# A change to a kernel

A Trainium2 kernel in raw Bass. Each change is traced through the code before it is run; then its result is given, and at the end why.

## The inputs

From the reference program:

~~~python
D_MODEL = 1024
BATCH = 1
SEQ = 128
DEPTH = 2
DEC_BATCH = 1
DEC_SEQ = 512
PAST_LEN = 128
GRID_W = 64
MIX_WIDTH = D_MODEL
CONV_CH = D_MODEL // 4
HYENA_CH = D_MODEL // 4
FOURIER_CH = D_MODEL // 4
HEAD_DIM = 64
N_Q_HEADS = (D_MODEL // 4) // HEAD_DIM
N_KV_HEADS = N_Q_HEADS // 2
Q_PER_KV = N_Q_HEADS // N_KV_HEADS
ATT_CH = N_Q_HEADS * HEAD_DIM
IN_COLS = 2 * CONV_CH + 3 * HYENA_CH + FOURIER_CH + (N_Q_HEADS + 2 * N_KV_HEADS) * HEAD_DIM
CONV_WIDTH = 31
SHORT_WIDTH = 3
HYENA_ORDER = 2
HYENA_EMB = 33
HYENA_FFN = 64
HYENA_DECAY_TARGET = 1e-2
HYENA_FAST_PCT = 0.3
HYENA_SLOW_PCT = 1.5
HYENA_SHIFT = 0.05
WINDOW = 128
ATT_BLOCK = 128
ROPE_BASE = 10000.0
N_GROUPS = 4
EXPERTS_PER_GROUP = 8
N_EXPERTS = N_GROUPS * EXPERTS_PER_GROUP
TOP_K = 2
D_EXPERT = 256
MOE_BLOCK = 256
N_MOD = 6
EPS = 1e-6
NEG_INF = -1e30
kernel_name = "hybrid_prefix_diffusion_trunk_step"
~~~

The reference program's inputs, by name, type and shape:

~~~text
x_prompt: float32 [1, 128, 1024]
x_sample: float32 [1, 512, 1024]
cache_k: float32 [1, 2, 128, 2, 64]
cache_v: float32 [1, 2, 128, 2, 64]
c: float32 [1, 1024]
c_ctx: float32 [1024]
ada_w: float32 [2, 1024, 6144]
ada_b: float32 [2, 6144]
norm1_g: float32 [2, 1024]
norm2_g: float32 [2, 1024]
w_in: float32 [2, 1024, 2048]
conv_dw_w: float32 [2, 31, 256]
conv_dw_b: float32 [2, 256]
conv_ln_g: float32 [2, 256]
conv_ln_b: float32 [2, 256]
hy_short_w: float32 [2, 3, 768]
hy_short_b: float32 [2, 768]
hy_fw1: float32 [2, 33, 64]
hy_fb1: float32 [2, 64]
hy_freq1: float32 [2, 64]
hy_fw2: float32 [2, 64, 64]
hy_fb2: float32 [2, 64]
hy_freq2: float32 [2, 64]
hy_fw3: float32 [2, 64, 1024]
hy_fb3: float32 [2, 1024]
hy_d: float32 [2, 2, 256]
attn_sink: float32 [2, 4]
w_out: float32 [2, 1024, 1024]
router_coarse_w: float32 [2, 1024, 4]
router_coarse_b: float32 [2, 4]
router_fine_w: float32 [2, 1024, 32]
router_fine_b: float32 [2, 32]
exp_gate: float32 [2, 32, 1024, 256]
exp_up: float32 [2, 32, 1024, 256]
exp_down: float32 [2, 32, 256, 1024]
norm_f_g: float32 [1024]
~~~

## The kernel

This version passes the check below. Parts that the changes do not touch are left out, as marked.

~~~python
import numpy as np
import concourse.bass as bass
from concourse import mybir
from contextlib import ExitStack
F32 = mybir.dt.float32
I32 = mybir.dt.int32
U32 = mybir.dt.uint32
ALU = mybir.AluOpType
ACT = mybir.ActivationFunctionType
AX = mybir.AxisListType
P = 128
D = 1024
# ... lines 13 to 15 left out
NT = T // P
DEPTH = 2
# ... lines 18 to 24 left out
NG, EPG, NE, FE = 4, 8, 32, 256
TOPK = 2
SLOTS = 2
# ... lines 28 to 30 left out
BR = 64
HALF = D // 2
NTHR = -(-T // BR)
NOVER = (T * TOPK - 1) // BR
NBLK = -(-(NE + NOVER) // SLOTS) * SLOTS
NSTAT = NE - 2 * SLOTS
# ... lines 37 to 89 left out
def trunk(nc, io, out):
    ctx = ExitStack()
    with ctx:
        def sem(name):
            return ctx.enter_context(nc.semaphore(name))
        def sb(name, shape, dt=F32):
            return ctx.enter_context(nc.sbuf_tensor(name, shape, dt))
        def at(base, off, *dims):
            n = int(np.prod(dims))
            v = base[:, off:off + n]
            if len(dims) == 1:
                return v
            names = "abcde"[:len(dims)]
            return v.rearrange("p (" + " ".join(names) + ") -> p " + " ".join(names),
                               **{x: d for x, d in zip(names[1:], dims[1:])})
        X = sb("X", [P, NT, D])
# ... lines 106 to 146 left out
        wgt_ = sb("wgt", [P, 2, NT])
        wgt = [wgt_[:, q, :] for q in range(2)]
        work = sb("work", [P, 8192])
        hflat = hT[:, :, :].rearrange("p k t -> p (k t)")
        yflat = yT[:, :, :].rearrange("p k t -> p (k t)")
# ... lines 152 to 179 left out
        feo = at(yflat, 0, 2, 2, 2, CH)
        fA = at(yflat, 2560, 2, 2, T)
        fm = at(yflat, 0, 2, T)
# ... lines 183 to 189 left out
        evod = [at(b, 2560, NT, 2, CH) for b in (yflat, hflat)]
        knew = at(yflat, 0, 2, NT, CH)
# ... lines 192 to 195 left out
        adarow = at(work, 7168, HALF)
        nbrow = [at(work, 5760 + l * P, P)[0:8 * KC, :] for l in range(DEPTH)]
        xn = [at(work, 2048, D), at(work, 6144, D)]
# ... lines 199 to 205 stand in the diff
        sg = at(work, 6144, SLOTS, FE)
        hid = at(work, 6656, SLOTS, FE)
        he = at(work, 7168, SLOTS, 2, BR)
        ycomb = [at(work, 2 * D * t, TOPK, D) for t in range(NT - 1)] + [at(yflat, 0, TOPK, D)]
        nfb = at(hflat, 2 * UNIT, D)
# ... lines 211 to 214 left out
        R = [0]
        def rt(*dims):
            o = R[0]
            R[0] += int(np.prod(dims))
            return at(yflat, o, *dims)
        ohs = at(work, 6144, 2 * NT, P)
        lg = at(work, 7680, NT, 36)
        ebt = at(work, 2 * D, NE, NE)
        R[0] = 0
# ... lines 224 to 232 left out
        gexp = kept(NT, NG)
# ... lines 234 to 239 left out
        before = kept(NT + 1, NE)
        assert R[0] <= 1120, R
        R[0] = 0
        gsum = rt(NT)
        ediff = rt(NT)
        emx = rt(NT)
        eden = rt(NT)
        ohr = rt(2 * NT, NE)
        over = rt(NE)
        cum = rt(NE)
        exc = rt(NE)
        thr = rt(NTHR)
        selr = rt(2, NT)
        sele = rt(2, NT)
        flo = rt(2, NT)
# ... lines 255 to 260 stand in the diff
        assert R[0] <= 3072, R
        ebi = sb("ebi", [P, NBLK], I32)
# ... lines 263 to 268 stand in the diff
        G_dram = nc.dram_tensor("g_scratch", (DEPTH, 2, 2, 2, HALF), F32, kind="Internal").ap()
        H_dram = nc.dram_tensor("h_scratch", (T, D), F32, kind="Internal").ap()
        K_dram = nc.dram_tensor("k_scratch", (2 * DEPTH, P, 2 * NT * CH), F32, kind="Internal").ap()
        Y_dram = nc.dram_tensor("y_scratch", (T * TOPK, D), F32, kind="Internal").ap()
# ... lines 273 to 290 left out
        dchain = sem("dchain")
# ... lines 292 to 358 left out
        gate_out = sem("gate_out")
        gate_in = sem("gate_in")
        wo_mm = sem("wo_mm")
        x_mid = sem("x_mid")
        hs_mm = sem("hs_mm")
        hs_ev = sem("hs_ev")
# ... lines 365 to 367 left out
        ro_exp = sem("ro_exp")
# ... lines 369 to 371 left out
        ro_tab = sem("ro_tab")
        ro_1h = sem("ro_1h")
# ... lines 374 to 379 stand in the diff
        xt_mm = sem("xt_mm")
        xe_ok = sem("xe_ok")
# ... lines 382 to 386 left out
        y_mm = sem("y_mm")
        ye_ok = sem("ye_ok")
# ... lines 389 to 391 left out
        d_yout = [sem(f"d_yout{s}") for s in range(SLOTS)]
        d_ic = sem("d_ic")
        d_xt = sem("d_xt")
        d_xe = sem("d_xe")
        d_g = sem("d_g")
        d_sg = sem("d_sg")
        d_hm = sem("d_hm")
        d_ht = sem("d_ht")
# ... lines 400 to 412 stand in the diff
        y_fin = sem("y_fin")
        per_layer = {s.num: n for s, n in (
# ... lines 415 to 421 left out
            (at_t, 20), (at_te, 20), (at_pv, 5), (at_o, 20), (yd_ok, 5),
            (hy_lay, 3), (hy_phase, 2), (hy_sine, 2), (hy_f, 10), (hy_raw, 10), (hy_abs, 10), (hy_eo, 10), (hy_norm, 2),
# ... lines 424 to 436 stand in the diff
        def wbuf(j, *dims):
            return at(ring[:, j % 4, :], 0, *dims)
        def w_count(l, j):
            return 16 * (2 + 3 * l + j // 4) + 16 * ((j % 4 == 3) * l + (j == OUT_U + 3)) + l * 32 * uses(0, gu_units, j % 4, NSTAT)
# ... lines 441 to 453 left out
        def dn_count(l, n):
            q = dn_slot(l, n)
            earlier = 16 * l * uses(0, dn_units, q, NSTAT) if q < SLOTS else 16 * apos.count(4)
# ... lines 457 to 476 left out
        def filter_parameters(eng, l):
            for dst, src in (
# ... lines 479 to 487 left out
                eng.dma_start(dst, src).then_inc(fpar_in, 16)
        @block.sync
        def _(sp):
# ... lines 491 to 512 left out
            def out_unit(l, j):
# ... lines 514 to 517 left out
                if j == 3:
                    w = io["w_out"][l][3 * CH:4 * CH, :].rearrange("(g r d) n -> g d r n", g=2, r=2)
                    for g in range(2):
                        sp.dma_start(wbuf(OUT_U + j, 2, D)[g * HD:(g + 1) * HD], w[g]).then_inc(w_full[j % 4], 16)
                    return
                w = io["w_out"][l].rearrange("(i p) n -> p i n", p=P)
                sp.dma_start(wbuf(OUT_U + j, 2, D), w[:, 2 * j:2 * j + 2, :]).then_inc(w_full[j % 4], 16)
# ... lines 525 to 531 left out
                    sp.dma_start(qkrot[32 * b:32 * b + 32, :, :], qkraw[32 * (b ^ 1):32 * (b ^ 1) + 32, :, 0:LS]).then_inc(at_rot, 16)
            def gates_out(l):
                sp.wait_ge(mods_ok, nth(l, mods_ok, 8))
# ... lines 535 to 542 stand in the diff
            sp.dma_start(X[:, 0:4, :], io["x_sample"][0].rearrange("(t p) d -> p t d", p=P)).then_inc(x_in, 16)
            sp.dma_start(X[:, 4, :], io["x_prompt"][0]).then_inc(x_in, 16)
            for dst, name in ((win, "win"), (fwd_s, "fwd_s"), (fwd_p, "fwd_p")):
                table(dst, name, win_in)
            for p in range(8):
                ada_piece(p)
            for l in range(DEPTH):
                if l == 0:
                    in_unit(l, 0)
                    in_unit(l, 1)
                    for dst, name in ((mix_p, "mix_p"), (mix_c, "mix_c"), (mix_s, "mix_s")):
                        table(dst, name, tab_in)
# ... lines 555 to 559 left out
                if l == 0:
                    for dst, name in ((rope, "rope"), (inv_p, "inv_p"), (iota, "iota")):
                        table(dst, name, tab_in)
# ... lines 563 to 589 left out
                if l == 0:
                    for p in range(27, 33):
# ... lines 592 to 598 stand in the diff
                        ada_piece(p)
                def gate_up_in(n, e, done):
# ... lines 601 to 605 left out
                def gate_up_next(n):
                    gate_up_in(n, l * NE + n, gu_sem(l, n) if n < NSTAT else d_wg[n % SLOTS])
                def down_next(n):
                    down_in(n, l * NE + n, dn_sem(l, n) if n < NSTAT else d_wd[n % SLOTS])
# ... lines 610 to 617 left out
                sp.wait_ge(wo_mm, nth(l, wo_mm, 10))
                gate_up_next(0)
                down_next(0)
# ... lines 621 to 627 stand in the diff
                for n in range(NSTAT + SLOTS - ahead_d):
                    if n + ahead_d == NSTAT and l > 0:
                        sp.wait_ge(over_clear, l)
                    if n + ahead_g < NSTAT + SLOTS:
                        sp.wait_ge(g_mm, nth(l, g_mm, n + 1))
                        gate_up_next(n + ahead_g)
                    sp.wait_ge(y_mm, nth(l, y_mm, n + 1))
                    down_next(n + ahead_d)
                sp.wait_ge(ro_tab, l + 1)
                turns = sp.value_load(nturn[0:1, 0:1], min_val=SLOTS, max_val=(NBLK - NSTAT) // SLOTS)
                with sp.Fori(1, turns) as j:
                    for s in range(SLOTS):
                        e = sp.value_load(ebi[0:1, bass.ds(j * SLOTS + (s + NSTAT), 1)], min_val=0, max_val=NE - 1)
                        sp.wait_ge(d_g, j * SLOTS + (s - 1))
                        gate_up_in(NSTAT + s, l * NE + e, d_wg[s])
                        sp.wait_ge(d_y, j * SLOTS + (s - 1))
# ... lines 644 to 654 stand in the diff
                if l + 1 < DEPTH:
                    in_unit(l + 1, 0)
                    in_unit(l + 1, 1)
                if l + 1 < DEPTH:
                    sp.wait_ge(over_done, 4 * (l + 1))
                    sp.sem_clear(over_range)
                    sp.sem_inc(over_clear)
            for t in range(NT):
                sp.wait_ge(y_fin, t + 1)
                dst = out["y_sample"][0, t * P:(t + 1) * P, :] if t < 4 else out["y_prompt"][0]
                sp.dma_start(dst, X[:, t, :]).then_inc(out_st, 16)
# ... lines 666 to 668 left out
        def _(pool):
            def parameters(l):
                for dst, src in (
# ... lines 672 to 683 left out
                    pool.dma_start(dst, src).then_inc(par_in, 16)
# ... lines 685 to 708 left out
            for l in range(DEPTH):
                for r0, name in ((0, "ada_b"), (6 * KC, "norm1_g"), (7 * KC, "norm2_g")):
                    src = io[name][l].rearrange("(r p) -> r p", p=P)
                    pool.dma_start(nbrow[l][r0:r0 + src.shape[0], :], src).then_inc(cond_in, 16)
# ... lines 713 to 729 left out
            for l in range(DEPTH):
# ... lines 731 to 762 left out
                for n in range(NSTAT):
# ... lines 764 to 769 left out
                    pool.wait_ge(ye_ok, nth(l, ye_ok, n + 1))
# ... lines 771 to 776 left out
                turns = pool.value_load(nturn[0:1, 0:1], min_val=SLOTS, max_val=(NBLK - NSTAT) // SLOTS)
                with pool.Fori(0, turns) as j:
                    for s in range(SLOTS):
                        pool.wait_ge(d_xg[s], j * 16 + 16)
                        pool.sem_inc(nop)
                        pool.wait_ge(d_yout[s], j * 16 + 16)
                        pool.sem_inc(nop)
                        pool.tensor_copy(icol[:, s, 0:1], tabs[:, 0, bass.ds(j * SLOTS + (SLOTS + s + NSTAT), 1)])
                        pool.tensor_copy(icol[:, s, 1:2], tabs[:, 1, bass.ds(j * SLOTS + (s + NSTAT), 1)]).then_inc(d_ic, 1)
                        pool.wait_ge(d_ic, j * SLOTS + (s + 1))
                        pool.sem_inc(nop)
                        pool.wait_ge(d_xt, j * SLOTS + (s + 1))
                        pool.sem_inc(nop)
                        gather_rows(s, icol[:, s, 0:1], d_xg[s])
                        pool.wait_ge(d_ye, j * SLOTS + (s + 2))
                        pool.sem_inc(nop)
                        scatter_rows(s, icol[:, s, 1:2], d_yout[s])
                for s in range(SLOTS):
                    pool.wait_ge(d_xg[s], turns * 16 + 16)
                    pool.sem_inc(nop)
                    pool.wait_ge(d_yout[s], turns * 16 + 16)
                    pool.sem_inc(nop)
                if l + 1 < DEPTH:
                    pool.dma_reset(over_range)
                    pool.sem_inc(over_done)
# ... lines 802 to 804 left out
        def _(pe):
# ... lines 806 to 883 left out
            def columns_of_x(l, n, t, banks):
# ... lines 885 to 887 left out
                for q in range(2):
                    for i in range(4):
                        k, dst = 4 * q + i, ps[:, banks[q], i * P:(i + 1) * P]
# ... lines 891 to 920 left out
            for l in range(DEPTH):
# ... lines 922 to 1143 left out
                def rows_of_h(t):
                    for q in range(2):
                        for i in range(4):
                            last = tr(ps[:, 2 + q, i * P:(i + 1) * P], hT[:, 4 * q + i, t * P:(t + 1) * P], ident)
                        last.then_inc(hs_mm, 1)
# ... lines 1149 to 1151 left out
                for t in range(NT):
                    for h in range(2):
                        n = 2 * t + h
                        if n >= 4:
                            pe.wait_ge(x_mid, nth(l, x_mid, 2 * (n - 4) + 1))
                        for k in range(KC):
                            last = mm(ps[:, (4, 6, 7, 0)[n % 4], :], yT[:, k, t * P:(t + 1) * P],
                                      wo[k // 2][:, k % 2, h * HALF:(h + 1) * HALF], start=(k == 0), stop=(k == KC - 1))
                            if k == KC - 1:
                                last.then_inc(wo_mm, 1)
# ... lines 1162 to 1171 left out
                        if h == 0 and t >= 1:
                            if t >= 2:
                                pe.wait_ge(hs_ev, nth(l, hs_ev, 2 * (t - 1)))
# ... lines 1175 to 1182 left out
                pe.wait_ge(hs_ev, nth(l, hs_ev, 2 * (NT - 1)))
                rows_of_h(NT - 1)
                pe.wait_ge(ro_oh, l + 1)
                pe.wait_ge(x_mid, nth(l, x_mid, 20))
# ... lines 1187 to 1189 left out
                pe.wait_ge(hs_ev, nth(l, hs_ev, 10))
                for n in range(2 * NT):
                    if n % NT == 0:
# ... lines 1193 to 1198 stand in the diff
                        last = tr(ps[:, 0, k * P:(k + 1) * P], xg[:, s, k * P:(k + 1) * P], ident)
                    return last
                def gate_up(s, n):
                    w = [units[i].rearrange("p (k f) -> p k f", k=KC) for i in gu_units[l][gu_slot(l, n)]]
                    for k in range(KC):
                        h, kb = k // 4, k % 4
                        for q in range(2):
                            last = mm(ps[BR * q:BR * q + BR, 1, 0:FE], xe[:, s, kb, BR * h:BR * h + BR], w[q][:, k, :],
                                      start=(k == 0), stop=(k == KC - 1))
                    return last
                def hidden_in(s):
                    for k in range(2):
                        last = tr(ps[:, 2, k * BR:(k + 1) * BR], hid[BR:P, s, k:FE:2], ident[BR:P, BR:P])
                    return last
                def down(s, n):
                    wd = units[dn_units[l][dn_slot(l, n)]].rearrange("p (k d) -> p k d", k=2)
                    for k in range(2):
                        for h in range(2):
                            last = mm(ps[BR * h:BR * h + BR, 3, :], he[:, s, k, :], wd[:, k, HALF * h:HALF * h + HALF],
# ... lines 1218 to 1221 left out
                for n in range(NSTAT):
# ... lines 1223 to 1252 left out
                    if n or l:
                        pe.wait_ge(ye_ok, nth(l, ye_ok, n))
                    down(s, n).then_inc(y_mm, 1)
                pe.wait_ge(ye_ok, nth(l, ye_ok, NSTAT))
                if l > 0:
                    pe.wait_ge(over_clear, l)
                turns = pe.value_load(nturn[0:1, 0:1], min_val=SLOTS, max_val=(NBLK - NSTAT) // SLOTS)
                pe.wait_ge(d_xg[0], 16)
                rows_in(0).then_inc(d_xt, 1)
                with pe.Fori(0, turns) as j:
                    for s in range(SLOTS):
                        i = j * SLOTS + (s + 1)
                        pe.wait_ge(d_xe, i)
                        pe.wait_ge(d_wg[s], j * 32 + 32)
                        gate_up(s, NSTAT + s).then_inc(d_g, 1)
# ... lines 1268 to 1273 left out
                        pe.sem_inc(nop)
# ... lines 1275 to 1277 left out
                        pe.wait_ge(d_ye, i)
                        down(s, NSTAT + s).then_inc(d_y, 1)
                pe.wait_ge(d_ye, turns * SLOTS + 1)
                if l + 1 < DEPTH:
                    pe.sem_inc(over_done)
# ... lines 1283 to 1291 left out
        def _(act):
            A = nc.scalar.activation
            def scaled_rows(l, n, t):
                act.wait_ge(st_dg, norm_event(l, n, t) + 1)
                rows = ycomb[t][:, 1, :] if l and n == 0 else xn[t % 2]
                A(rows, X[:, t, :], ACT.Copy, scale=stat[:, 2, n, t:t + 1]).then_inc(xn_ok, 1)
            def statistics(l, n, t, out_):
                e = norm_event(l, n, t)
                A(out_, X[:, t, :], ACT.Square, accum_out=stat[:, 0, n, t:t + 1]).then_inc(st_sq, 1)
                act.wait_ge(st_sq, e + 1)
                A(stat[:, 1, n, t:t + 1], stat[:, 0, n, t:t + 1], ACT.Sqrt, bias=epsc[:, :], scale=1.0 / D).then_inc(st_rt, 1)
            def modulate(l, n, t, bank):
# ... lines 1304 to 1306 left out
                for i in range(4):
                    last = A(hT[:, i, t * P:(t + 1) * P], ps[:, bank, i * P:(i + 1) * P], ACT.Identity,
                             scale=gain[:, l, n, i, g:g + 1], bias=mods[:, l, 2 * n, i, g:g + 1])
                last.then_inc(h_act, 1)
            def ada_rows(l, b):
                act.wait_ge(a_used, 24 * l + 8 * b + 8)
                r0, r1 = ((0, P), (64, P), (0, 64))[b]
                A(adarow[r0:r1, :], ps[r0:r1, 5, :], ACT.Copy).then_inc(row_ev, 1)
# ... lines 1315 to 1323 left out
            def filter_even(l, o, f):
# ... lines 1325 to 1328 left out
                A(ek[l][:, f, :, :], ps[:, FB, :].rearrange("p (q c) -> p q c", q=2), ACT.Copy).then_inc(hy_es, 1)
            def filter_store(l, o):
# ... lines 1331 to 1334 left out
                A(knew[:, :, 4, :], ps[:, FB, :].rearrange("p (q c) -> p q c", q=2), ACT.Copy).then_inc(hy_ke, 1)
# ... lines 1336 to 1346 left out
            def raw_rows(t):
                act.wait_ge(n_mm, 2 * t + 1)
                A(hT[:, 0:4, t * P:(t + 1) * P], ps[:, (0, 2)[t % 2], :].rearrange("p (k t) -> p k t", k=4), ACT.Copy).then_inc(h_act, 1)
# ... lines 1350 to 1378 left out
            for l in range(DEPTH):
# ... lines 1380 to 1396 left out
                for t in range(NT):
                    act.wait_ge(fo_x, nth(l, fo_x, t + 1))
                    A(fX[:, t, :], ps[:, t, 0:CH], ACT.Copy).then_inc(fo_xe, 1)
# ... lines 1400 to 1419 left out
                A(kraw[:, 0:LS], ps[:, 4, :], ACT.Copy).then_inc(at_ev, 1)
                A(kraw[:, LS:T], ps[:, 2, P:2 * P], ACT.Copy).then_inc(at_ev, 1)
                act.wait_ge(at_mm, nth(l, at_mm, 4))
                A(vtok[:, 0:4, :], ps[:, 6, :].rearrange("p (t c) -> p t c", t=4), ACT.Copy).then_inc(at_ev, 1)
                act.wait_ge(at_mm, nth(l, at_mm, 5))
                A(vtok[:, 4, :], ps[:, 7, P:2 * P], ACT.Copy)
                A(kvo[:, :, :], ps[:, 7, 0:256].rearrange("p (q c) -> p q c", q=2), ACT.Copy).then_inc(at_ev, 1)
                for c in range(2):
                    act.wait_ge(fo_b, nth(l, fo_b, c + 1))
                    A(fm[:, c, 0:LS], ps[:, 3 + c, :], ACT.Copy)
                    A(fm[:, c, LS:T], ps[:, 5 + c, 0:LP], ACT.Copy).then_inc(fo_be, 1)
# ... lines 1431 to 1437 left out
                for m in range(6):
                    last = A(u[m][:, LS:T], ps[:, (3, 6)[m // 4], m % 4 * P:(m % 4 + 1) * P], ACT.Identity,
                             scale=tap(m, 1), bias=tap(m, 3))
# ... lines 1441 to 1456 left out
                def middle_tap(m):
                    act.wait_ge(hy_u, nth(l, hy_u, m + 2))
                    A(u[m][:, 0:LS], ps[:, 7, :], ACT.Identity, scale=tap(m, 1), bias=tap(m, 3)).then_inc(hy_u1, 1)
# ... lines 1460 to 1463 left out
                for i in range(NT):
                    nk = (3, 4, 4, 3, 1)[i]
                    for h in range(4):
# ... lines 1467 to 1469 left out
                        A(probT[:, h, 0:nk * P], ps[:, 4 + h % 2, 0:nk * P], ACT.Copy).then_inc(at_te, 1)
# ... lines 1471 to 1476 left out
                for o in range(2):
                    for c in range(2):
                        act.wait_ge(hy_zt, nth(l, hy_zt, 2 * o + c + 1))
                        A(zs[:, 0:4, c * P:(c + 1) * P], ps[:, c, :].rearrange("p (t c) -> p t c", t=4), ACT.Copy)
                        A(zs[:, 4, c * P:(c + 1) * P], ps[:, 2 + c, 0:P], ACT.Copy).then_inc(hy_z, 1)
                    for f in range(2):
                        act.wait_ge(hy_fz, nth(l, hy_fz, 3 * o + 2 + f))
                        A(ez[:, f, :, :], ps[:, 2 * f, :].rearrange("p (q c) -> p q c", q=2), ACT.Copy).then_inc(hy_ez, 1)
# ... lines 1485 to 1487 left out
                def store_rows(t):
                    for q in range(2):
                        act.wait_ge(hs_mm, nth(l, hs_mm, 2 * t + q + 1))
                        if q == 0 and (l or t >= 2):
                            act.wait_ge(hs_st[t % 2], nth(l, hs_st[t % 2], 16 * (t // 2)))
                        A(htok[:, t % 2, :].rearrange("p (b k a) -> p k a b", b=KC, k=KC)[:, 4 * q:4 * q + 4, :, :],
                          ps[:, 2 + q, :].rearrange("p (k a b) -> p k a b", k=4, b=KC), ACT.Copy).then_inc(hs_ev, 1)
                    act.wait_ge(hs_ev, nth(l, hs_ev, 2 * t + 2))
                    act.dma_start(H_dram[t * P:(t + 1) * P, :], htok[:, t % 2, :]).then_inc(hs_st[t % 2], 16)
                for t in range(NT):
                    act.wait_ge(x_mid, nth(l, x_mid, 4 * t + 4))
# ... lines 1499 to 1511 left out
                A(gexp[:, :, :], gt[:, :, :], ACT.Exp).then_inc(ro_exp, 1)
                act.wait_ge(ro_sub, nth(l, ro_sub, 2))
                A(emx[:, :], ediff[:, :], ACT.Exp).then_inc(ro_exp, 1)
# ... lines 1515 to 1520 left out
                def rows_out(s):
                    return A(xe[:, s, :, :], ps[:, 0, :].rearrange("p (k t) -> p k t", k=4), ACT.Copy)
                act.wait_ge(xt_mm, nth(l, xt_mm, 1))
                rows_out(0).then_inc(xe_ok, 1)
                for n in range(NSTAT):
                    s = n % SLOTS
                    act.wait_ge(g_mm, nth(l, g_mm, n + 1))
                    A(sg[BR:P, s, :], ps[0:BR, 1, 0:FE], ACT.Silu).then_inc(sg_ok, 1)
# ... lines 1529 to 1538 stand in the diff
                        elif n == 5:
                            filter_sine(l + 1, 1)
                        elif 6 <= n < 6 + NT:
# ... lines 1542 to 1548 left out
                        elif n in (20, 21):
                            filter_even(l + 1, 1, n - 20)
                        elif n == 22:
# ... lines 1552 to 1558 stand in the diff
                with act.Fori(0, turns) as j:
                    for s in range(SLOTS):
                        act.wait_ge(d_g, j * SLOTS + (s + 1))
# ... lines 1562 to 1582 stand in the diff
                        modulate(l + 1, 0, t - 2, (4, 6)[t % 2])
                    if t < NT:
                        act.wait_ge(x_new, nth(l, x_new, t + 1))
                        statistics(l + 1, 0, t, ycomb[t][:, 1, :])
        @block.vector
        def _(dve):
            V = nc.vector
            chain = [0]
            def step(ins):
                chain[0] += 1
                ins.then_inc(dchain, 1)
                dve.wait_ge(dchain, chain[0])
            def bc(ap, n):
                return ap.rearrange("p (a b) -> p a b", b=1).to_broadcast([P, ap.shape[1], n])
            def row(ap, n):
                return ap.rearrange("p (b a) -> p b a", b=1).to_broadcast([P, n, ap.shape[1]])
            def root(l, n, t):
                e = norm_event(l, n, t)
                dve.wait_ge(st_rt, e + 1)
                return V.reciprocal(stat[:, 2, n, t:t + 1], stat[:, 1, n, t:t + 1])
# ... lines 1603 to 1610 left out
            def add_bias(l, slot_, part, src):
                V.tensor_tensor(mods[:, l, slot_, :, :], src, bc(nb[:, l, part, :], 2), ALU.add).then_inc(mods_ok, 1)
            def norm_gain(l, n, ready):
                dve.wait_ge(mods_ok, nth(l, mods_ok, ready))
                V.scalar_tensor_tensor(out=gain[:, l, n, :, :], in0=mods[:, l, 2 * n + 1, :, :], scalar=1.0,
                                       in1=bc(nb[:, l, 6 + n, :], 2), op0=ALU.add, op1=ALU.mult).then_inc(mods_ok, 1)
            def conditioning(l, b):
# ... lines 1618 to 1623 left out
                if b == 0:
                    src = ps[:, (4, 2)[l], :].rearrange("p (q j r) -> p j q r", q=4, j=4)
                    for part in range(2):
                        add_bias(l, part, part, src[:, 2 * part:2 * part + 2, :, 0:2])
                else:
                    src = ps[:, 5, 0:256].rearrange("p (q j r) -> p j q r", q=4, j=2)
# ... lines 1630 to 1673 left out
            def filter_norm(l, o):
                dve.wait_ge(hy_norm, 2 * l + o + 1)
                step(V.tensor_scalar(rnorm[:, o, :], ps[:, FB + 1, 0:4], EPS, None, ALU.add))
                V.reciprocal(rnorm[:, o, :], rnorm[:, o, :]).then_inc(hy_rn, 1)
# ... lines 1678 to 1708 left out
            for l in range(DEPTH):
# ... lines 1710 to 1851 left out
                def residual(t, h):
# ... lines 1853 to 1855 left out
                    dve.wait_ge(wo_mm, nth(l, wo_mm, n + 1))
                    V.tensor_tensor(rtmp[:, h, :], ps[:, (4, 6, 7, 0)[n % 4], :], g1b[:, g, cols], ALU.mult).then_inc(x_mid, 1)
                    dve.wait_ge(x_mid, nth(l, x_mid, 2 * n + 1))
                    V.tensor_tensor(X[:, t, cols], X[:, t, cols], rtmp[:, h, :], ALU.add).then_inc(x_mid, 1)
                def choose(a, b):
# ... lines 1861 to 1876 left out
                    for g in range(NG):
                        last = V.tensor_tensor(lfm[:, a:b, g * EPG:(g + 1) * EPG], lf[:, :, g * EPG:(g + 1) * EPG],
                                               goh[:, a:b, g:g + 1].to_broadcast([P, n, EPG]), ALU.add)
                    step(last)
                    for q in range(2):
                        step(V.tensor_reduce(top[q][:, a:b], m_, AX.X, ALU.max))
                        step(V.tensor_tensor(l_, m_, bc(top[q][:, a:b], NE), ALU.is_lt))
                        step(V.scalar_tensor_tensor(out=l_, in0=l_, scalar=1000.0, in1=ids, op0=ALU.mult, op1=ALU.add))
                        step(V.tensor_reduce(tidx[:, q, a:b], l_, AX.X, ALU.min))
                        step(V.tensor_tensor(oh[:, q, a:b, :], ids, bc(tidx[:, q, a:b], NE), ALU.is_equal))
# ... lines 1887 to 1898 left out
                dve.wait_ge(gate_in, nth(l, gate_in, 16))
# ... lines 1900 to 1912 left out
                    root(l, 1, t).then_inc(st_dg, 1)
                modulate(l, 1, NT - 1, 0)
# ... lines 1915 to 1920 stand in the diff
                ohf = oh.rearrange("p q t e -> p q (t e)")
                ohe = oh.rearrange("p q t e -> p (q t) e")
                step(V.tensor_scalar(extra, ps[:, 4, NT * NE:(NT + 1) * NE], -1.0, 0.0, ALU.add, ALU.max))
                V.tensor_tensor(ohr.rearrange("p (q t) e -> p q (t e)", q=2), ohf, row(rank, 2), ALU.mult)
                step(V.tensor_scalar(extra, extra, BR.bit_length() - 1, None, ALU.arith_shift_right))
                V.tensor_copy(over[:, :], extra)
                step(V.tensor_reduce(selr.rearrange("p a b -> p (a b)"), ohr, AX.X, ALU.add))
# ... lines 1928 to 1932 left out
                step(V.tensor_reduce(sele.rearrange("p a b -> p (a b)"), ohr, AX.X, ALU.add))
# ... lines 1934 to 1939 left out
                step(V.tensor_tensor(ft, bc(sr, NTHR - 1), row(thr[:, 1:NTHR], 2 * NT), ALU.is_ge))
                step(V.tensor_reduce(fl, ft, AX.X, ALU.add))
                V.scalar_tensor_tensor(out=sr, in0=fl, scalar=-float(BR), in1=sr, op0=ALU.mult, op1=ALU.add)
# ... lines 1943 to 1946 left out
                step(V.tensor_tensor(ohb[:, :, :], row(iota[:, 0:NBLK + SLOTS], 2 * NT), bc(bk, NBLK + SLOTS), ALU.is_equal))
                V.tensor_tensor(ohb[:, :, :], ohb[:, :, :], bc(iota[:, P:P + 2 * NT], NBLK + SLOTS), ALU.mult)
# ... lines 1949 to 1954 stand in the diff
                V.tensor_copy(ebi[:, 0:NE], iota[:, 0:NE])
                V.tensor_scalar(ebi[:, NE:NBLK], ebf[:, :], float(NE - 1), None, ALU.min)
                step(V.tensor_scalar(nturn[:, 1:2], cum[:, NE - 1:NE], float(NE - NSTAT + 1), None, ALU.add))
# ... lines 1958 to 1960 left out
                slots = ps[:, 7, 0:NBLK + SLOTS]
                step(V.tensor_scalar(tabz[:, :], slots, 0.0, 8192.0, ALU.is_equal, ALU.mult))
                step(V.scalar_tensor_tensor(out=tabf[:, :], in0=slots, scalar=-1.0, in1=tabz[:, :], op0=ALU.add, op1=ALU.add))
                step(V.tensor_copy(tabi[:, 1, :], tabf[:, :]))
                step(V.tensor_scalar(tabi[:, 0, :], tabi[:, 1, :], 1, 1, ALU.arith_shift_right, ALU.logical_shift_left))
# ... lines 1966 to 1983 stand in the diff
                        elif n == 4:
                            filter_sine(l + 1, 1)
# ... lines 1986 to 1998 left out
                            filter_norm(l + 1, 1)
                        elif n == 24:
# ... lines 2001 to 2030 stand in the diff
                    elif 1 <= t <= NT:
                        i = t - 1
                        if i == 0:
                            dve.wait_ge(tab_in, 160)
# ... lines 2035 to 2042 stand in the diff
          "exp_down norm_f_g").split()
OUTPUTS = {"y_prompt": (1, LP, D), "y_sample": (1, LS, D), "state_k": (1, DEPTH, LP, 2, HD),
           "state_v": (1, DEPTH, LP, 2, HD)}
def program(nc, arrays):
    io = {}
    for name, a in arrays.items():
        io[name] = nc.dram_tensor("in_" + name, a.shape, mybir.dt.from_np(a.dtype), kind="ExternalInput").ap()
# ... lines 2050 to 2060 left out
~~~

## The check

Each version is built for the chip and then run in the instruction-level simulator with its race detector on. The run must end, and the outputs must be finite and agree with the reference within bounds. A version can fail by a data race, a semaphore race, a deadlock, NaN or inf, wrong values, a read of memory that it has not written, or a refusal by the build. The simulator fills memory that was never written with NaN and refuses most reads of bytes that still belong to an earlier tile.

## Change 1, to the kernel above

~~~diff
--- before.py
+++ after.py
@@ -199,7 +199,8 @@
         g1b = at(work, 0, 2, D)
         rtmp = at(work, 3072, 2, HALF)
         htok = at(work, 4096, 2, D)
-        g2b = at(yflat, 3072, 2, D)
+        g2h = at(yflat, 3072, 2, HALF)
+        geff = at(yflat, 4096, SLOTS, HALF)
         xg = at(work, 0, SLOTS, HALF)
         xe = at(work, 1024, SLOTS, 4, 2 * BR)
         ye = at(work, 2048, SLOTS, HALF)
@@ -255,6 +256,7 @@
         flt = rt(2, NT, NTHR - 1)
         ohb = rt(2 * NT, NBLK + SLOTS)
         blk = rt(2, NT)
+        ohw = rt(2 * NT, NBLK + SLOTS)
         ebf = rt(NBLK - NE)
         tabf = rt(NBLK + SLOTS)
         tabz = rt(NBLK + SLOTS)
@@ -263,6 +265,8 @@
         nturn = sb("nturn", [P, 2], I32)
         tabs = sb("tabs", [P, 2, NBLK + SLOTS], I32)
         tabi = sb("tabi", [P, 2, NBLK + SLOTS], I32)
+        wsl = sb("wsl", [P, 2, NBLK + SLOTS])
+        wcol = sb("wcol", [P, SLOTS, 2])
         halfi = sb("halfi", [P, 1], I32)
         icol = sb("icol", [P, SLOTS, 2], I32)
         ps = ctx.enter_context(nc.psum_tensor("ps", [P, 8, 512], F32))
@@ -374,6 +378,7 @@
         ro_tm = sem("ro_tm")
         ro_tok = sem("ro_tok")
         ro_w = sem("ro_w")
+        ro_wm = sem("ro_wm")
         wd_full = [sem(f"wd_full{s}") for s in range(SLOTS)]
         xg_in = [sem(f"xg_in{s}") for s in range(SLOTS)]
         y_out = [sem(f"y_out{s}") for s in range(SLOTS)]
@@ -400,13 +405,13 @@
         d_he = sem("d_he")
         d_y = sem("d_y")
         d_ye = sem("d_ye")
+        d_gf = sem("d_gf")
         nop = sem("nop")
         over_range = range(d_wg[0].num, nop.num + 1)
-        assert len(over_range) == 19, "the semaphores of the overflow loop lie in one range"
+        assert len(over_range) == 20, "the semaphores of the overflow loop lie in one range"
         over_done = sem("over_done")
         over_clear = sem("over_clear")
         yc_in = [sem(f"yc_in{t}") for t in range(NT)]
-        yc_first = sem("yc_first")
         yc_sum = sem("yc_sum")
         x_new = sem("x_new")
         out_st = sem("out_st")
@@ -424,13 +429,13 @@
             (hy_rn, 2), (hy_k, 6), (hy_es, 4), (hy_kd, 4), (hy_ke, 2), (hy_sum, 14), (k_out, 32), (k_in, 32),
             (hy_u, 7), (hy_u1, 7), (hy_uc, 7), (hy_zt, 4), (hy_z, 4), (hy_dz, 4), (hy_fz, 6), (hy_ez, 4),
             (hy_y, 6), (hy_inv, 4), (hy_zn, 4),
-            (gate_out, 64), (gate_in, 32), (wo_mm, 10), (x_mid, 20), (hs_mm, 10), (hs_ev, 10),
+            (gate_out, 64), (gate_in, 48), (wo_mm, 10), (x_mid, 20), (hs_mm, 10), (hs_ev, 10),
             (hs_st[0], 48), (hs_st[1], 32), (ro_mm, 5), (ro_lg, 2), (ro_sub, 2), (ro_exp, 2), (ro_oh, 1), (ro_rank, 1), (ro_tab, 1),
             (ro_1h, 2), (ro_tm, 1), (ro_tok, 1), (ro_w, 1),
             (xg_in[0], 8 * NSTAT), (xg_in[1], 8 * NSTAT), (y_out[0], 8 * NSTAT - 16), (y_out[1], 8 * NSTAT - 16),
             (xt_mm, NSTAT), (xe_ok, NSTAT), (g_mm, NSTAT), (sg_ok, NSTAT), (hm_ok, NSTAT), (ht_mm, NSTAT),
             (he_ok, NSTAT), (y_mm, NSTAT), (ye_ok, NSTAT),
-            *((s, 16) for s in yc_in), (yc_first, 5), (yc_sum, 10), (x_new, 5))}
+            *((s, 16) for s in yc_in), (ro_wm, 1), (yc_sum, 5), (x_new, 5))}
         def nth(l, s, n):
             return per_layer[s.num] * l + n
         CONV_U, FOUR_U, ATT_U, HY_U, OUT_U = 0, 2, 3, 5, 8
@@ -535,8 +540,8 @@
                 for r in range(2):
                     for g in range(2):
                         sp.dma_start(G_dram[l, r, g], grow[64 * r + g:64 * r + 64:32, l, :]).then_inc(gate_out, 16)
-            def gate_rows(l, r, dst):
-                src = G_dram[l, r].rearrange("(a g) h c -> a (g h c)", a=1).to_broadcast([P, 2 * D])
+            def gate_rows(l, dst):
+                src = G_dram[l, 0].rearrange("(a g) h c -> a (g h c)", a=1).to_broadcast([P, 2 * D])
                 sp.dma_start(dst.rearrange("p g d -> p (g d)"), src).then_inc(gate_in, 16)
             table(feat, "feat", const_in)
             table(sq, "sq", const_in)
@@ -592,7 +597,7 @@
                         ada_piece(p)
                 sp.wait_ge(hy_y, nth(l, hy_y, 6))
                 sp.wait_ge(gate_out, nth(l, gate_out, 64))
-                gate_rows(l, 0, g1b)
+                gate_rows(l, g1b)
                 if l == 0:
                     sp.wait_ge(hy_zn, nth(l, hy_zn, 4))
                     for p in range(33, 48):
@@ -621,7 +626,9 @@
                 sp.wait_ge(a_used, 24 * DEPTH)
                 gate_up_next(1)
                 down_next(1)
-                gate_rows(l, 1, g2b)
+                for h in range(2):
+                    src = G_dram[l, 1:2, :, h, :].to_broadcast([BR, 2, HALF])
+                    sp.dma_start(g2h[BR * h:BR * h + BR, :, :], src).then_inc(gate_in, 16)
                 if l:
                     sp.wait_ge(hs_mm, nth(l, hs_mm, 10))
                     gate_up_next(3)
@@ -644,11 +651,11 @@
                         down_in(NSTAT + s, l * NE + e, d_wd[s])
                 if l + 1 == DEPTH:
                     sp.dma_start(nfb, io["norm_f_g"].rearrange("(a d) -> a d", a=1).to_broadcast([P, D])).then_inc(tab_in, 16)
-                sp.wait_ge(ro_w, l + 1)
                 sp.wait_ge(k_out, 16 * 2 * DEPTH)
                 for s in range(SLOTS):
                     sp.wait_ge(y_out[s], nth(l + 1, y_out[s], 0))
                     sp.wait_ge(d_yout[s], turns * 16 + 16)
+                sp.wait_ge(d_xe, turns * SLOTS + 1)
                 yrow = Y_dram.rearrange("(t p k) d -> t p (k d)", p=P, k=TOPK)
                 for t in range(NT):
                     sp.dma_start(ycomb[t].rearrange("p k d -> p (k d)"), yrow[t]).then_inc(yc_in[t], 16)
@@ -1193,6 +1200,15 @@
                         pe.wait_ge(ro_1h, nth(l, ro_1h, n // NT + 1))
                     last = mm(ps[:, 7, 0:NBLK + SLOTS], ohs[:, n, :], ohb[:, n, :], start=(n == 0), stop=(n == 2 * NT - 1))
                 last.then_inc(ro_tm, 1)
+                pe.wait_ge(ro_w, l + 1)
+                for q in range(2):
+                    for t in range(NT - 1):
+                        mm(ps[:, 5, 0:NBLK + SLOTS], ohs[:, q * NT + t, :], ohw[:, q * NT + t, :],
+                           start=(q + t == 0), stop=(q * NT + t == 2 * NT - 2))
+                for q in range(2):
+                    last = mm(ps[:, 5, P:P + NBLK + SLOTS], ohs[:, q * NT + NT - 1, :], ohw[:, q * NT + NT - 1, :],
+                              start=(q == 0), stop=(q == 1))
+                last.then_inc(ro_wm, 1)
                 pe.wait_ge(ro_tok, l + 1)
                 def rows_in(s):
                     for k in range(4):
@@ -1529,10 +1545,6 @@
                     if n + 1 < NSTAT:
                         act.wait_ge(xt_mm, nth(l, xt_mm, n + 2))
                         rows_out(1 - s).then_inc(xe_ok, 1)
-                    act.wait_ge(y_mm, nth(l, y_mm, n + 1))
-                    if n >= SLOTS:
-                        act.wait_ge(y_out[s], nth(l, y_out[s], 16 * (n // SLOTS)))
-                    A(ye[:, s, :], ps[:, 3, :], ACT.Copy).then_inc(ye_ok, 1)
                     if l + 1 < DEPTH:
                         if n == 3:
                             filter_sine(l + 1, 0)
@@ -1552,7 +1564,6 @@
                             filter_store(l + 1, 1)
                 if l > 0:
                     act.wait_ge(over_clear, l)
-                act.sem_inc(d_ye)
                 turns = act.value_load(nturn[0:1, 0:1], min_val=SLOTS, max_val=(NBLK - NSTAT) // SLOTS)
                 act.wait_ge(d_xt, 1)
                 rows_out(0).then_inc(d_xe, 1)
@@ -1562,21 +1573,10 @@
                         A(sg[BR:P, s, :], ps[0:BR, 1, 0:FE], ACT.Silu).then_inc(d_sg, 1)
                         act.wait_ge(d_xt, j * SLOTS + (s + 2))
                         rows_out(1 - s).then_inc(d_xe, 1)
-                        act.wait_ge(d_y, j * SLOTS + (s + 1))
-                        act.wait_ge(d_yout[s], j * 16 + 16)
-                        A(ye[:, s, :], ps[:, 3, :], ACT.Copy).then_inc(d_ye, 1)
                 if l + 1 < DEPTH:
                     act.sem_inc(over_done)
                 A(stat[:, 1, 0, 0:1], epsc[:, :], ACT.Sqrt)
-                act.wait_ge(ro_w, l + 1)
-                def weigh(t):
-                    act.wait_ge(yc_in[t], nth(l, yc_in[t], 16))
-                    A(ycomb[t][:, 0, :], ycomb[t][:, 0, :], ACT.Copy, scale=wgt[0][:, t:t + 1]).then_inc(yc_first, 1)
-                weigh(0)
-                weigh(1)
                 for t in range(NT + 2):
-                    if t + 2 < NT:
-                        weigh(t + 2)
                     if l + 1 < DEPTH and 1 <= t <= NT:
                         scaled_rows(l + 1, 0, t - 1)
                     if l + 1 < DEPTH and t >= 2:
@@ -1915,6 +1915,12 @@
                 choose(EARLY, NT)
                 V.tensor_tensor(ediff[:, :], top[1][:, :], top[0][:, :], ALU.subtract).then_inc(ro_sub, 1)
                 V.tensor_scalar(thr[:, :], iota[:, 0:NTHR], float(BR), None, ALU.mult)
+                dve.wait_ge(ro_exp, nth(l, ro_exp, 1))
+                step(V.tensor_reduce(gsum[:, :], gexp[:, :, :], AX.X, ALU.add))
+                dve.wait_ge(ro_exp, nth(l, ro_exp, 2))
+                step(V.scalar_tensor_tensor(out=eden[:, :], in0=emx[:, :], scalar=1.0, in1=gsum[:, :], op0=ALU.add, op1=ALU.mult))
+                step(V.reciprocal(wgt[0][:, :], eden[:, :]))
+                step(V.tensor_tensor(wgt[1][:, :], wgt[0][:, :], emx[:, :], ALU.mult))
                 dve.wait_ge(ro_rank, l + 1)
                 rank = ps[:, 4, 0:NT * NE]
                 extra = tabi[:, 0, 0:NE]
@@ -1949,6 +1955,10 @@
                 for q in range(2):
                     V.tensor_tensor(ohs[:, q * NT:(q + 1) * NT, :], row(iota[:, 0:P], NT), bc(sr[:, q * NT:(q + 1) * NT], P),
                                     ALU.is_equal).then_inc(ro_1h, 1)
+                dve.wait_ge(ro_1h, nth(l, ro_1h, 2))
+                V.scalar_tensor_tensor(out=ohw[:, :, :], in0=ohb[:, :, :], scalar=0.0,
+                                       in1=bc(wgt_[:, :, :].rearrange("p q t -> p (q t)"), NBLK + SLOTS),
+                                       op0=ALU.is_gt, op1=ALU.mult).then_inc(ro_w, 1)
                 eover = ebt[:, 0:NBLK - NE, :]
                 step(V.tensor_tensor(eover, row(cum[:, :], NBLK - NE), bc(iota[:, 0:NBLK - NE], NE), ALU.is_le))
                 step(V.tensor_reduce(ebf[:, :], eover, AX.X, ALU.add))
@@ -1966,18 +1976,24 @@
                 step(V.tensor_scalar(tabi[:, 1, :], tabi[:, 1, :], 1, None, ALU.logical_shift_left))
                 V.tensor_tensor(tabs[:, :, :], tabi[:, :, :], halfi[:, 0:1].rearrange("p (a b) -> p a b", b=1)
                                 .to_broadcast([P, 2, NBLK + SLOTS]), ALU.bitwise_or).then_inc(ro_tok, 1)
-                dve.wait_ge(ro_exp, nth(l, ro_exp, 1))
-                step(V.tensor_reduce(gsum[:, :], gexp[:, :, :], AX.X, ALU.add))
-                dve.wait_ge(ro_exp, nth(l, ro_exp, 2))
-                step(V.scalar_tensor_tensor(out=eden[:, :], in0=emx[:, :], scalar=1.0, in1=gsum[:, :], op0=ALU.add, op1=ALU.mult))
-                step(V.reciprocal(wgt[0][:, :], eden[:, :]))
-                V.tensor_tensor(wgt[1][:, :], wgt[0][:, :], emx[:, :], ALU.mult).then_inc(ro_w, 1)
+                dve.wait_ge(ro_wm, l + 1)
+                step(V.tensor_copy(wsl[:, :, :], ps[:, 5, 0:2 * P].rearrange("p (g n) -> p g n", g=2)[:, :, 0:NBLK + SLOTS]))
+                dve.wait_ge(gate_in, nth(l, gate_in, 48))
+                def slot_gates(s, columns):
+                    step(V.tensor_scalar(geff[:, s, :], g2h[:, 1, :], columns[:, 1:2], None, ALU.mult))
+                    step(V.scalar_tensor_tensor(out=geff[:, s, :], in0=g2h[:, 0, :], scalar=columns[:, 0:1], in1=geff[:, s, :],
+                                                op0=ALU.mult, op1=ALU.add))
                 for n in range(NSTAT):
                     s = n % SLOTS
+                    slot_gates(s, wsl[:, :, n])
                     dve.wait_ge(sg_ok, nth(l, sg_ok, n + 1))
                     V.tensor_tensor(hid[BR:P, s, :], sg[BR:P, s, :], ps[BR:P, 1, 0:FE], ALU.mult).then_inc(hm_ok, 1)
                     dve.wait_ge(ht_mm, nth(l, ht_mm, n + 1))
                     V.tensor_copy(he[:, s, :, :].rearrange("p k t -> p (k t)"), ps[:, 2, 0:2 * BR]).then_inc(he_ok, 1)
+                    dve.wait_ge(y_mm, nth(l, y_mm, n + 1))
+                    if n >= SLOTS:
+                        dve.wait_ge(y_out[s], nth(l, y_out[s], 16 * (n // SLOTS)))
+                    V.tensor_tensor(ye[:, s, :], ps[:, 3, :], geff[:, s, :], ALU.mult).then_inc(ye_ok, 1)
                     if l + 1 < DEPTH:
                         if n == 2:
                             filter_sine(l + 1, 0)
@@ -2001,30 +2017,40 @@
                             small_parameters(l + 1)
                 if l > 0:
                     dve.wait_ge(over_clear, l)
+                dve.sem_inc(d_ye)
                 turns = dve.value_load(nturn[0:1, 0:1], min_val=SLOTS, max_val=(NBLK - NSTAT) // SLOTS)
                 with dve.Fori(0, turns) as j:
                     for s in range(SLOTS):
                         i = j * SLOTS + (s + 1)
+                        V.tensor_copy(wcol[:, s, :], wsl[:, :, bass.ds(j * SLOTS + (s + NSTAT), 1)]).then_inc(d_gf, 1)
+                        dve.wait_ge(d_gf, j * (3 * SLOTS) + (3 * s + 1))
+                        dve.sem_inc(nop)
+                        V.tensor_scalar(geff[:, s, :], g2h[:, 1, :], wcol[:, s, 1:2], None, ALU.mult).then_inc(d_gf, 1)
+                        dve.wait_ge(d_gf, j * (3 * SLOTS) + (3 * s + 2))
+                        dve.sem_inc(nop)
+                        V.scalar_tensor_tensor(out=geff[:, s, :], in0=g2h[:, 0, :], scalar=wcol[:, s, 0:1], in1=geff[:, s, :],
+                                               op0=ALU.mult, op1=ALU.add).then_inc(d_gf, 1)
                         dve.wait_ge(d_sg, i)
                         V.tensor_tensor(hid[BR:P, s, :], sg[BR:P, s, :], ps[BR:P, 1, 0:FE], ALU.mult).then_inc(d_hm, 1)
                         dve.wait_ge(d_ht, i)
                         V.tensor_copy(he[:, s, :, :].rearrange("p k t -> p (k t)"), ps[:, 2, 0:2 * BR]).then_inc(d_he, 1)
+                        dve.wait_ge(d_y, i)
+                        dve.sem_inc(nop)
+                        dve.wait_ge(d_yout[s], j * 16 + 16)
+                        dve.sem_inc(nop)
+                        dve.wait_ge(d_gf, j * (3 * SLOTS) + (3 * s + 3))
+                        V.tensor_tensor(ye[:, s, :], ps[:, 3, :], geff[:, s, :], ALU.mult).then_inc(d_ye, 1)
                 if l + 1 < DEPTH:
                     dve.sem_inc(over_done)
-                dve.wait_ge(gate_in, nth(l, gate_in, 32))
                 for t in range(NT + 2):
                     if t < NT:
-                        dve.wait_ge(yc_first, nth(l, yc_first, t + 1))
-                        V.scalar_tensor_tensor(out=ycomb[t][:, 0, :], in0=ycomb[t][:, 1, :], scalar=wgt[1][:, t:t + 1],
-                                               in1=ycomb[t][:, 0, :], op0=ALU.mult, op1=ALU.add).then_inc(yc_sum, 1)
+                        dve.wait_ge(yc_in[t], nth(l, yc_in[t], 16))
+                        V.tensor_tensor(X[:, t, :], X[:, t, :], ycomb[t][:, 0, :], ALU.add).then_inc(yc_sum, 1)
                     if 1 <= t <= NT:
                         if l + 1 < DEPTH:
                             root(l + 1, 0, t - 1).then_inc(st_dg, 1)
                         else:
                             step(root(DEPTH, 0, t - 1))
-                    if t < NT:
-                        dve.wait_ge(yc_sum, nth(l, yc_sum, 2 * t + 1))
-                        V.tensor_tensor(ycomb[t][:, 0, :], ycomb[t][:, 0, :], g2b[:, t // 4, :], ALU.mult).then_inc(yc_sum, 1)
                     if l + 1 < DEPTH:
                         if t >= 2:
                             modulate(l + 1, 0, t - 2, (5, 7)[t % 2])
@@ -2035,8 +2061,8 @@
                         V.scalar_tensor_tensor(out=X[:, i, :], in0=X[:, i, :], scalar=stat[:, 2, 0, i:i + 1], in1=nfb,
                                                op0=ALU.mult, op1=ALU.mult).then_inc(y_fin, 1)
                     if t < NT:
-                        dve.wait_ge(yc_sum, nth(l, yc_sum, 2 * t + 2))
-                        V.tensor_tensor(X[:, t, :], X[:, t, :], ycomb[t][:, 0, :], ALU.add).then_inc(x_new, 1)
+                        dve.wait_ge(yc_sum, nth(l, yc_sum, t + 1))
+                        V.tensor_tensor(X[:, t, :], X[:, t, :], ycomb[t][:, 1, :], ALU.add).then_inc(x_new, 1)
 INPUTS = ("x_prompt x_sample cache_k cache_v c c_ctx ada_w ada_b norm1_g norm2_g w_in conv_dw_w conv_dw_b "
           "conv_ln_g conv_ln_b hy_short_w hy_short_b hy_fw1 hy_fb1 hy_freq1 hy_fw2 hy_fb2 hy_freq2 hy_fw3 hy_fb3 "
           "hy_d attn_sink w_out router_coarse_w router_coarse_b router_fine_w router_fine_b exp_gate exp_up "
~~~

### Trace

1. Inventory, in diff order.
 - `g2b` (yflat 3072..5119) becomes `g2h` (3072..4095) and `geff` (4096..5119).
 - `ohw` joins the `rt` scratch in yflat. `wsl` and `wcol` are new SBUF tensors.
 - `ro_wm` and `d_gf` are new, `yc_first` goes, and the range assertion becomes 20.
 - Per layer, `gate_in` is 48, `yc_sum` 5, `ro_wm` 1.
 - SP loads g2h by two half-partition DMAs, drops the `ro_w` wait and adds a `d_xe` wait.
 - PE adds ten matmuls into bank 5.
 - ACT loses the ye copies, the `d_ye` priming and `weigh`.
 - DVE computes wgt earlier, forms ohw, copies wsl, builds geff, writes ye from bank 3, and adds both Y rows to X.

2. Space. T=640, NT=5, NTHR=10, NOVER=1279//64=19, NBLK=52, NSTAT=28, NBLK+SLOTS=54. The rt sum is 4·5 + 320 + 3·32 + 10 + 3·10 = 476, then flt 90, ohb 540, blk 10, ohw 540, ebf 20, tabf 54, tabz 54, giving 1784, under 3072. geff ends at 5120 = 8·640, the end of yflat. New SBUF is 432+16 bytes per partition. ycomb[4] covers yflat 0..2047, below g2h.

3. Does ohw carry the right weight? ohb holds block one-hot times an id. The later `in0=slots, scalar=-1.0` shows ids start at 1, so `is_gt` 0 recovers the one-hot. wgt_ flattened as (q t) has index q*NT+t, the order of ohs. The step on wgt[1] finishes before ohw reads it, and `ro_1h` covers ohb and ohs. The values are right.

4. Bank 5 groups. The first group starts at q=0,t=0 and stops at q=1,t=3, since 5+3=8=2·5-2. The second starts in columns 128..181 after the first is over. The Trainium skill (PSUM) says a first matmul clears bits over the bank but not data, so columns 0..53 keep their sums. The DVE copy reads exactly [0:54] of each 128-column half after `ro_wm` reaches l+1. Group 0 is t 0..3 and group 1 is t=4, matching `t // 4` in the removed line.

5. Can other users of bank 5 collide? Among the printed ones are `adarow`, `conditioning` and `modulate(l+1,...)`. `modulate` for the next layer follows x_new. The next layer's filter matmuls depend on FB, whose lines are left out; DVE serves no `hm_ok` for n=0 until wsl is copied, so PE passes no hidden_in before that copy.

6. Cycle at the router? DVE waits `ro_exp` 2 after issuing `ro_sub` 2; ACT needs only `ro_sub` for emx. PE waits `ro_w`, issued before `ro_tok`; DVE waits `ro_wm` only after issuing `ro_tok`. Nothing is circular in the printed lines.

7. g2h. `G_dram[l, 1:2, :, h, :]` is [1,2,512] broadcast to 64 partitions; the destination g2h[64h:64h+64] is [64,2,512]. The down projection puts column half h in partitions 64h.., so the halves agree. gate_in: 16 for g1b, then 32 more, so 48 at l=0 and 96 at l=1; DVE's first wait is 48l+16. SP issues them after `wo_mm` 10, so yT is no longer read, and before anything that needs static progress. This closes.

8. Static loop. n=0: geff[0] is made by two steps, each waited; then `sg_ok`, hid, `ht_mm`, he, `y_mm` 1, ye. n=2: `y_out[0]` ≥16. n=27: `y_out[1]` ≥ 16·13=208=8·28-16. Does writing geff[0] at n=2 meet ye's read at n=0? DVE passed `y_mm` 2 at n=1, and PE's down(1) had waited `ye_ok` 1, so that read is complete. Bank 3 is guarded by PE's `ye_ok` n. ye reads one PSUM and one SBUF input, both from partition 0, which VectorE may do.

9. ACT lost its `y_mm` wait. Does it overwrite too early? rows_out(1-s) follows `g_mm` n+1, so gate_up(n-1) is done with xe[1-s]. sg[s] at n follows `g_mm` n+1, and PE's earlier hidden_in needed `hm_ok`, so DVE has read n-2. DVE now runs its filter step n after `y_mm` n+1. A PE filter matmul before down(n) that needed DVE's filter result of the same n would hang; lines 1223-1252 are left out. The printed DVE stages (2, 4) each precede ACT's (3, 5) by one turn, and no printed line makes such a wait.

10. Overflow loop, j=0,s=0: DVE primes d_ye to 1, d_gf goes 1, 2, 3 with waits 1, 2, 3; `d_y` 1, `d_yout[0]` 16, ye gives d_ye 2, which Pool awaits (0+0+2). j=0,s=1: d_gf 4..6. j=1,s=0: waits 7, 8, 9, `d_yout` 32. Last possible, j=11,s=1: column 22+1+28=51 of 54; d_gf 72. The priming increment is a sequencer one and could run ahead of the last static ye, but PE also waits `ye_ok` NSTAT.

11. Shape: `wcol[:, s, :]` is [P,2] while the source is [P,2,1]. Is that refused? `add_bias` in the passing code adds a [P,2,4,2] source into the [P,8,2] `mods` slice, with equal element counts, so a differing rank alone is accepted by that builder call; tensor_copy is likely the same, though not shown.

12. Clear range. d_gf is created between d_ye and nop: 19+1=20. over_done still gets PE, ACT, DVE, Pool = 4. Last d_gf is awaited by DVE before ye. Last d_xe (2·turns+1) was previously ordered through ACT's later ye copy, whose `d_ye` increment PE waits for; SP now waits it directly before clearing.

13. Combine. SP's ycomb DMAs cover all of work. Scatter completion (`d_yout`) implies ye, he and hid are finished, and `d_xe` covers xe and PE's reads of xg. The dropped `ro_w` wait protected gsum/emx in yflat 0..; DVE finished those before the static loop. DVE: X += row 0, `yc_sum` 5l+t+1, X += row 1, x_new. ACT's Square into ycomb[t][:,1,:] follows x_new. Both rows already carry weight and gate, so the sum equals the old result up to rounding. ACT's scaled_rows(t-1) needs root(t-1), which DVE issues in turn t without needing ACT's turn t.

14. Weighing. No printed fault remains. The riskiest places are the DVE filter work now behind `y_mm` (unseen PE order) and the rank-differing wcol copy. The riskiest access whose order changes, SP's ycomb write over xe, is closed by `sp.wait_ge(d_xe, turns * SLOTS + 1)`. The forecast is a pass.

Verdict before the run: it passes the check (chance of passing: 77 in 100).

### Result

The version passed the check.

## Why change 1 passed

A near version failed with a data race:

~~~text
RaceCondition: Single-core race (core 0)
READ(wcol) without proper synchronization with prior op WRITE(wcol) which is DVE instruction #717, but this READ is only synchronized with DVE instructions through #715.
Prior Instruction I-8566 : DVE TensorCopy out=[dt.float32@wcol_set:[[4, 128], [1, 2]]] in=[dt.float32@wsl_set:R[DVE_tmp_8573][[108, 128], [54, 2]]]  update:S[dchain]++1
[cut]
~~~

From that version to this one:

~~~diff
--- before.py
+++ after.py
@@ -406,7 +406,8 @@
         d_y = sem("d_y")
         d_ye = sem("d_ye")
+        d_gf = sem("d_gf")
         nop = sem("nop")
         over_range = range(d_wg[0].num, nop.num + 1)
-        assert len(over_range) == 19, "the semaphores of the overflow loop lie in one range"
+        assert len(over_range) == 20, "the semaphores of the overflow loop lie in one range"
         over_done = sem("over_done")
         over_clear = sem("over_clear")
@@ -655,4 +656,5 @@
                     sp.wait_ge(y_out[s], nth(l + 1, y_out[s], 0))
                     sp.wait_ge(d_yout[s], turns * 16 + 16)
+                sp.wait_ge(d_xe, turns * SLOTS + 1)
                 yrow = Y_dram.rearrange("(t p k) d -> t p (k d)", p=P, k=TOPK)
                 for t in range(NT):
@@ -2021,6 +2023,12 @@
                     for s in range(SLOTS):
                         i = j * SLOTS + (s + 1)
-                        step(V.tensor_copy(wcol[:, s, :], wsl[:, :, bass.ds(j * SLOTS + (s + NSTAT), 1)]))
-                        slot_gates(s, wcol[:, s, :])
+                        V.tensor_copy(wcol[:, s, :], wsl[:, :, bass.ds(j * SLOTS + (s + NSTAT), 1)]).then_inc(d_gf, 1)
+                        dve.wait_ge(d_gf, j * (3 * SLOTS) + (3 * s + 1))
+                        dve.sem_inc(nop)
+                        V.tensor_scalar(geff[:, s, :], g2h[:, 1, :], wcol[:, s, 1:2], None, ALU.mult).then_inc(d_gf, 1)
+                        dve.wait_ge(d_gf, j * (3 * SLOTS) + (3 * s + 2))
+                        dve.sem_inc(nop)
+                        V.scalar_tensor_tensor(out=geff[:, s, :], in0=g2h[:, 0, :], scalar=wcol[:, s, 0:1], in1=geff[:, s, :],
+                                               op0=ALU.mult, op1=ALU.add).then_inc(d_gf, 1)
                         dve.wait_ge(d_sg, i)
                         V.tensor_tensor(hid[BR:P, s, :], sg[BR:P, s, :], ps[BR:P, 1, 0:FE], ALU.mult).then_inc(d_hm, 1)
@@ -2028,5 +2036,8 @@
                         V.tensor_copy(he[:, s, :, :].rearrange("p k t -> p (k t)"), ps[:, 2, 0:2 * BR]).then_inc(d_he, 1)
                         dve.wait_ge(d_y, i)
+                        dve.sem_inc(nop)
                         dve.wait_ge(d_yout[s], j * 16 + 16)
+                        dve.sem_inc(nop)
+                        dve.wait_ge(d_gf, j * (3 * SLOTS) + (3 * s + 3))
                         V.tensor_tensor(ye[:, s, :], ps[:, 3, :], geff[:, s, :], ALU.mult).then_inc(d_ye, 1)
                 if l + 1 < DEPTH:
~~~

The easiest place to break was the DVE chain in the overflow loop: `wcol` is copied from `wsl`, two instructions build `geff[:, s, :]`, and the `ye` multiply reads it. These are same-engine read-after-writes, and the Trainium skill (VectorE) says the DRAIN does not make such a pair safe without a semaphore.

The passing version gives the chain `d_gf`, whose waits move with the trip: `j * (3 * SLOTS) + (3 * s + 1)`, then `+ 2` and `+ 3`. That is 1, 2, 3 at j=0, s=0 and 7, 8, 9 at j=1, s=0, one new increment per wait. DVE waits for the last value before `ye`, and `d_gf` lies in the range that is cleared between layers.

The near version called `step(...)` there. `chain[0]` is a Python count taken when the body is traced once, while `dchain` gains six per trip. From the second trip of layer 0 on, each fixed wait is already met; `dchain` stays ahead of the Python count, so layer 1's first trip is not ordered either. The message names this pair's writer: the TensorCopy from `wsl` to `wcol` that updates `dchain`, #717, with the reader synchronized only through #715. The trip is not printed; likely it is not layer 0's first, since there the fixed values still match. The deciding rule comes from the code: a build-time wait constant on a semaphore that the loop only raises orders at most the first trip.

On a chip. No chip run of this version is shown, and a pass in the simulator leaves that open.

The trace in hindsight. The forecast was right. Step 10 decided it: it ran the `d_gf` waits as 1, 2, 3, then 4..6, then 7, 8, 9, up to 72 at j=11, s=1, and these recount. It never asked why the loop abandons `step`, and step 14 ranked other places as riskier. Step 11's doubt, left as "likely the same", is settled for the build and simulator: the message shows that copy built, with out `[1, 2]` and in `[54, 2]`. Steps 5 and 9 rested on left-out FB and PE filter lines; the pass settles them for the simulator only.

To carry over. When a dependent chain of Vector instructions moves into a `Fori` body and its waits are on a semaphore that the loop only raises, check that every wait value grows with the loop index by the number of increments per trip; there a helper that counts in Python at build time orders at most the first trip, and its count lags the semaphore after the loop.
